# Transformer block with sparse attention, gated mixing and product-key expert layer

A Trainium2 kernel in Tile, and a series of changes to it. Each change is traced through the code, then its result is given.

The first phase normalises 512 tokens, runs projections as three-term split matmuls on TensorE, applies top-k masked attention and a gated spatial branch, and leaves the second normalised input in `hh` and `hl`. The second phase picks expert keys with `top16` and `choose`, writes dense gates for the first 384 tokens to `gd` in 24 chunks, and computes expert activations ahead, some kept in `stash` and some spilled to `ad`. The last loop runs over 128 groups of experts: it multiplies an activation tile by its gates on VectorE, splits the product, and accumulates against a split group of `v_rows` into six PSUM tiles. The last 128 tokens instead gather their chosen rows with `gather` and accumulate into `h2l`. Rotating tile slots, and the recorded reads and writes of each tile, order loads, splits, matmuls and reuse.

## The inputs

The reference program's inputs, by name, type and shape:

~~~text
x: float32 [1, 512, 1024]
positions: int32 [1, 512]
norm1_g: float32 [1, 1024]
w_in: float32 [1, 1024, 4164]
v_norm_g: float32 [1, 512]
v_norm_b: float32 [1, 512]
spatial_w: float32 [1, 4, 128, 128]
spatial_b: float32 [1, 4, 128]
kv_norm_g: float32 [1, 256]
w_uk: float32 [1, 256, 128]
w_uv: float32 [1, 256, 128]
q_norm_g: float32 [1, 128]
k_norm_g: float32 [1, 128]
w_a_out: float32 [1, 512, 1024]
w_b_out: float32 [1, 512, 1024]
w_o: float32 [1, 1024, 1024]
norm2_g: float32 [1, 1024]
peer_wq: float32 [1, 1024, 2048]
peer_subkeys: float32 [1, 8, 2, 128, 128]
peer_u: float32 [1, 16384, 1024]
peer_v: float32 [1, 16384, 1024]
~~~

## The kernel

This version passes the check below.

~~~python
import math
from contextlib import ExitStack, nullcontext
import concourse.bass as bass
import concourse.tile as tile
from concourse import mybir
from concourse.masks import make_identity
from concourse._compat import with_exitstack
F32 = mybir.dt.float32
F32R = mybir.dt.float32r
F16 = mybir.dt.float16
I32 = mybir.dt.int32
U32 = mybir.dt.uint32
AF = mybir.ActivationFunctionType
ALU = mybir.AluOpType
AX = mybir.AxisListType
PSUM = bass.MemoryType.PSUM
DRAM = bass.MemoryType.DRAM
P = 128
S = 512
D = 1024
NB = S // P
KC = D // P
NH = 4
HD = 128
IH = 4
ID = 64
LAT = 256
PH = 8
PK = 16
EPS = 1e-6
ATT_SCALE = HD ** -0.5
NEG = -1e30
FILL = -3.0e38
MARK = -3.4e38
CO = {}
_o = 0
for _n, _w in (("inv", 16), ("vg", 512), ("vb", 512), ("kvg", 256),
               ("qg", 128), ("kg", 128), ("sb", 512)):
    CO[_n] = (_o, _o + _w)
    _o += _w
NCST = _o
TWO_PI = 2.0 * math.pi
def _trim(v, bits):
    m, e = math.frexp(v)
    return math.ldexp(math.floor(m * (1 << bits)) / (1 << bits), e)
PI1 = _trim(TWO_PI, 11)
PI2 = _trim(TWO_PI - PI1, 11)
PI3 = TWO_PI - PI1 - PI2
@with_exitstack
def kernel_body(ctx: ExitStack, tc: tile.TileContext, x, pos, cst, wtok, wsm, wcol, wkv, spt,
                             wab, wo, wq, skt, g1b, g2b, u_rows, ut, v_rows, out, dbg=None):
    nc = tc.nc
    V, G, A, T, SY = nc.vector, nc.gpsimd, nc.scalar, nc.tensor, nc.sync
    const = ctx.enter_context(tc.tile_pool(name="const", bufs=1))
    wp = ctx.enter_context(tc.tile_pool(name="wp", bufs=3))
    dram = ctx.enter_context(tc.tile_pool(name="dram", bufs=1, space=DRAM))
    ident = const.tile([P, P], F32, name="ident")
    make_identity(nc, ident)
    def c(n):
        a, b = CO[n]
        return cs[:, a:b]
    RAW = 3
    NSG = 10
    TK = 12
    NW = 8
    def load_w(src, wp=wp, raws=RAW):
        raw = wp.tile([P, D], F32, name="wraw", tag="wraw", bufs=raws)
        hi = wp.tile([P, D], F32R, name="whi", tag="whi")
        lo = wp.tile([P, D], F32R, name="wlo", tag="wlo")
        SY.dma_start(raw, src)
        A.copy(hi, raw)
        V.tensor_tensor(lo, raw, hi.bitcast(F32), ALU.subtract)
        return hi, lo
    def mm3(ps, lh, ll, rh, rl, start, stop):
        T.matmul(ps, lh, rh, start=start, stop=False)
        T.matmul(ps, lh, rl, start=False, stop=False)
        return T.matmul(ps, ll, rh, start=False, stop=stop)
    half = const.tile([P, 16], F32, name="half")
    G.memset(half, -0.5)
    def rstd(pool, ss, n, w, name):
        v = pool.tile([P, w], F32, name=name + "v", tag=f"rs_v{w}")
        r = pool.tile([P, w], F32, name=name + "r", tag=f"rs_r{w}")
        t = pool.tile([P, w], F32, name=name + "t", tag=f"rs_t{w}")
        V.tensor_scalar(v, ss, 1.0 / n, EPS, ALU.mult, ALU.add)
        G.tensor_tensor(r, v, half[:, :w], ALU.pow)
        if w == 1:
            V.scalar_tensor_tensor(t, r, v, r, ALU.mult, ALU.mult)
        else:
            V.tensor_tensor(t, r, r, ALU.mult)
            V.tensor_tensor(t, t, v, ALU.mult)
        V.tensor_scalar(t, t, -0.5, 1.5, ALU.mult, ALU.add)
        V.tensor_tensor(r, r, t, ALU.mult)
        return r
    def norm_block(pool, psp, b, row, gain, hi, lo, xs):
        ss = pool.tile([P, 1], F32, name="ss")
        if b % 2:
            V.tensor_tensor_reduce(out=xs, in0=row, in1=row, scale=1.0, scalar=0.0, op0=ALU.mult, op1=ALU.add,
                                   accum_out=ss)
        else:
            A.activation(xs, row, AF.Square, accum_out=ss)
        r = rstd(pool, ss, D, 1, "n")
        V.scalar_tensor_tensor(xs, row, r, gain, ALU.mult, ALU.mult)
        bs = slice(b * P, (b + 1) * P)
        for k0 in range(0, KC, 4):
            ps = psp.tile([P, 4, P], F32, name="ps_tr", tag="mm")
            for k in range(4):
                T.transpose(ps[:, k, :], xs[:, (k0 + k) * P:(k0 + k + 1) * P], ident)
            A.copy(hi[:, k0:k0 + 4, bs], ps)
            V.tensor_tensor(lo[:, k0:k0 + 4, bs], ps, hi[:, k0:k0 + 4, bs].bitcast(F32), ALU.subtract)
    hy = ctx.enter_context(tc.tile_pool(name="hy", bufs=1))
    acts = []
    ND = S - P
    def expert_mm(ps, hi, lo, c0, c1):
        for k in range(KC):
            kk = slice(k * P, (k + 1) * P)
            mm3(ps[:, c0:c1], hi[:, kk], lo[:, kk], hh[:, k, c0:c1], hl[:, k, c0:c1], k == 0, k == KC - 1)
    NMM = 5
    with ExitStack() as c1:
        mm = c1.enter_context(tc.tile_pool(name="mm", bufs=NMM, space=PSUM))
        sm = c1.enter_context(tc.tile_pool(name="sm", bufs=8 - NMM, space=PSUM))
        tp = c1.enter_context(tc.tile_pool(name="tp", bufs=1, side="right"))
        sgp = c1.enter_context(tc.tile_pool(name="sgp", bufs=NSG, side="right"))
        yh = hy.tile([P, KC, S], F32R, name="yh", tag="th")
        yl = hy.tile([P, KC, S], F32R, name="yl", tag="tl")
        yah, yal, ybh, ybl = yh[:, :4], yl[:, :4], yh[:, 4:], yl[:, 4:]
        xh = tp.tile([P, KC, S], F32R, name="xh", tag="th")
        xl = tp.tile([P, KC, S], F32R, name="xl", tag="tl")
        def tok_group(src, lhs_h, lhs_l, name, keep=None, done=None, finish=None):
            ps = [mm.tile([P, S], F32, name=f"{name}{b}", tag="mm") for b in range(NB)]
            def part(kp, b, hi, lo):
                bs = slice(b * P, (b + 1) * P)
                for kk in range(2):
                    k = 2 * kp + kk
                    ks = slice(kk * 512, (kk + 1) * 512)
                    mm3(ps[b], lhs_h[:, k, bs], lhs_l[:, k, bs], hi[:, ks], lo[:, ks], k == 0, k == KC - 1)
            if keep is None:
                for kp in range(4):
                    hi, lo = load_w(src(kp))
                    for b in range(NB):
                        part(kp, b, hi, lo)
            else:
                ws = [load_w(src(kp), keep, 2) for kp in range(4)]
                for b in range(NB):
                    for kp in range(4):
                        part(kp, b, *ws[kp])
                    if done and 0 < b < NB - 1:
                        done(b - 1, ps[b - 1])
                if done:
                    finish(ps)
            return ps
        cos = tp.tile([P, NB, 16], F32, name="cos")
        sin = tp.tile([P, NB, 16], F32, name="sin")
        with tc.tile_pool(name="xin", bufs=4, reuse_waits="tile") as xp:
            g1c = tp.tile([P, KC], F32, name="g1c")
            ssx = tp.tile([P, NB], F32, name="ssx")
            ws = []
            ps_ck = [mm.tile([P, S], F32, name=f"pt2{b}", tag="mm") for b in range(NB)]
            def ck_part(kp, b):
                hi, lo = ws[kp]
                bs = slice(b * P, (b + 1) * P)
                for kk in range(2):
                    k = 2 * kp + kk
                    ks = slice(kk * 512, (kk + 1) * 512)
                    mm3(ps_ck[b], xh[:, k, bs], xl[:, k, bs], hi[:, ks], lo[:, ks], k == 0, k == KC - 1)
            PARTS = ((), ((0, 0), (0, 1)), ((1, 0), (1, 1), (0, 2), (1, 2)),
                     ((2, 0), (2, 1), (2, 2), (0, 3), (1, 3), (2, 3), (3, 0), (3, 1), (3, 2), (3, 3)))
            xts = []
            for b in range(NB):
                xt = xp.tile([P, D], F32, name="xt")
                SY.dma_start(xt, x[b * P:(b + 1) * P, :])
                xts.append(xt)
                if b == 0:
                    SY.dma_start(g1c, g1b)
                bs = slice(b * P, (b + 1) * P)
                for k0 in range(0, KC, 4):
                    ps = sm.tile([P, 4, P], F32, name="ps_tr", tag="sm")
                    for k in range(4):
                        T.transpose(ps[:, k, :], xt[:, (k0 + k) * P:(k0 + k + 1) * P], ident)
                    for k in range(k0, k0 + 4):
                        sq_after = A.activation(xh[:, k, bs], ps[:, k - k0, :], AF.Copy, scale=g1c[:, k:k + 1])
                    for k in range(k0, k0 + 4):
                        V.scalar_tensor_tensor(xl[:, k, bs], ps[:, k - k0, :], g1c[:, k:k + 1],
                                               xh[:, k, bs].bitcast(F32), ALU.mult, ALU.subtract)
                ws.append(load_w(wtok[8 + b], xp, 2))
                for kp, bb in PARTS[b]:
                    ck_part(kp, bb)
            junk = xp.tile([P, D], F32, name="junk", bufs=1)
            with tc.issue_after(sq_after.ins):
                for b in range(NB):
                    A.activation(junk, xts[b], AF.Square, accum_out=ssx[:, b:b + 1])
            rx = rstd(tp, ssx, D, NB, "x")
            ones = xp.tile([P, P], F32, name="ones", bufs=1)
            G.memset(ones, 1.0)
            rxb = tp.tile([P, S], F32, name="rxb")
            pr = sm.tile([P, S], F32, name="prx", tag="sm")
            for b in range(NB):
                dr = xp.tile([P, P], F32, name="dr", bufs=2)
                V.tensor_scalar(dr, ident, rx[:, b:b + 1], None, ALU.mult)
                T.matmul(pr[:, b * P:(b + 1) * P], ones, dr, start=True, stop=True)
            A.copy(rxb, pr)
            with tc.tile_pool(name="rp", bufs=1) as rp:
                pi = rp.tile([P, NB], I32, name="pi")
                SY.dma_start(pi, pos)
                inv = rp.tile([P, 16], F32, name="inv")
                SY.dma_start(inv, cst[:, :16])
                pf = rp.tile([P, NB], F32, name="pf")
                V.tensor_copy(pf, pi)
                n_ = [0]
                def tmp():
                    n_[0] += 1
                    return rp.tile([P, NB * 16], F32, name=f"rt{n_[0]}")
                MAGIC = 1.5 * 2.0 ** 23
                def rne(src, scale):
                    t = tmp()
                    V.tensor_scalar(t, src, scale, None, ALU.mult)
                    V.tensor_scalar(t, t, MAGIC, MAGIC, ALU.add, ALU.subtract)
                    return t
                def sub_mul(xx, k, cc):
                    t = tmp()
                    V.scalar_tensor_tensor(t, k, -cc, xx, ALU.mult, ALU.add)
                    return t
                def reduce(xx):
                    k = rne(xx, 1.0 / TWO_PI)
                    return sub_mul(sub_mul(sub_mul(xx, k, PI1), k, PI2), k, PI3)
                ang = tmp()
                V.tensor_tensor(ang.rearrange("p (b i) -> p b i", b=NB),
                                pf.unsqueeze(2).to_broadcast([P, NB, 16]),
                                inv.unsqueeze(1).to_broadcast([P, NB, 16]), ALU.mult)
                a2 = rne(ang, 2.0 ** -20)
                rem = sub_mul(ang, a2, 2.0 ** 20)
                a1 = rne(rem, 2.0 ** -9)
                a0 = sub_mul(rem, a1, 2.0 ** 9)
                acc = reduce(a0)
                for k, p2 in ((a1, 9), (a2, 20)):
                    m = math.fmod(2.0 ** p2, TWO_PI)
                    if m > math.pi:
                        m -= TWO_PI
                    mh = math.copysign(_trim(abs(m), 11), m)
                    t = tmp()
                    V.tensor_scalar(t, k, mh, None, ALU.mult)
                    t = reduce(t)
                    t = sub_mul(t, k, -(m - mh))
                    t2 = tmp()
                    V.tensor_tensor(t2, acc, t, ALU.add)
                    acc = t2
                acc = reduce(acc)
                lim = 3.1415925
                V.tensor_scalar(acc, acc, lim, -lim, ALU.min, ALU.max)
                A.activation(sin.rearrange("p b i -> p (b i)"), acc, AF.Sin)
                neg = tmp()
                V.tensor_scalar(neg, acc, -1.0, None, ALU.mult)
                V.tensor_tensor(neg, neg, acc, ALU.min)
                V.tensor_scalar(neg, neg, math.pi / 2, None, ALU.add)
                A.activation(cos.rearrange("p b i -> p (b i)"), neg, AF.Sin)
        att = c1.enter_context(ExitStack())
        pp = att.enter_context(tc.tile_pool(name="pp", bufs=1, reuse_waits="tile"))
        sc = att.enter_context(tc.tile_pool(name="sc", bufs=2, reuse_waits="tile"))
        cs = pp.tile([P, NCST], F32, name="cs")
        SY.dma_start(cs, cst)
        spw = pp.tile([P, 4, P], F32, name="spw")
        SY.dma_start(spw, spt)
        G.affine_select(spw, spw, pattern=[[0, 4], [1, P]], compare_op=ALU.is_ge, fill=0.0, base=0,
                        channel_multiplier=-1)
        wkvs = pp.tile([P, 2, 256], F32, name="wkvs")
        SY.dma_start(wkvs, wkv)
        ps = ps_ck
        ck = [sc.tile([P, S], F32, name=f"ck{b}", tag="tk", bufs=TK) for b in range(NB)]
        for b in range(NB):
            if b % 2:
                A.activation(ck[b], ps[b], AF.Copy, scale=rx[:, b:b + 1])
            else:
                V.tensor_scalar(ck[b], ps[b], rx[:, b:b + 1], None, ALU.mult)
        NS = 68
        smr = wp.tile([P, D], F32, name="wraw", tag="wraw", bufs=RAW)
        smh = wp.tile([P, D], F32R, name="whi", tag="whi")
        sml = wp.tile([P, D], F32R, name="wlo", tag="wlo")
        SY.dma_start(smr[:, :KC * NS], wsm)
        A.copy(smh[:, :KC * NS], smr[:, :KC * NS])
        V.tensor_tensor(sml[:, :KC * NS], smr[:, :KC * NS], smh[:, :KC * NS].bitcast(F32), ALU.subtract)
        kiw = [pp.tile([P, NS], F32, name=f"kiw{b}") for b in range(NB)]
        pk = sm.tile([P, S], F32, name="pk", tag="sm")
        for k in range(KC):
            ks = slice(k * NS, (k + 1) * NS)
            mm3(pk[:NS], smh[:, ks], sml[:, ks], xh[:, k, :], xl[:, k, :], k == 0, k == KC - 1)
        kw = sc.tile([NS, S], F32, name="kw", tag="w", bufs=NW)
        A.copy(kw, pk[:NS])
        pk = sm.tile([P, S], F32, name="pk2", tag="sm")
        for b in range(NB):
            T.transpose(pk[:, b * P:b * P + NS], kw[:, b * P:(b + 1) * P], ident[:NS, :NS])
        for b in range(NB):
            A.activation(kiw[b], pk[:, b * P:b * P + NS], AF.Copy, scale=rx[:, b:b + 1])
        def rope(t, b, nh, w, half):
            v = t.rearrange("p (h w) -> p h w", h=nh)
            x1, x2 = v[:, :, :half], v[:, :, half:2 * half]
            st = 16 // half
            cc = cos[:, b, ::st].unsqueeze(1).to_broadcast([P, nh, half])
            ss = sin[:, b, ::st].unsqueeze(1).to_broadcast([P, nh, half])
            ts = [sc.tile([P, 64], F32, name=f"rp{i}", tag=f"rp{i}")[:, :nh * half]
                  .rearrange("p (h w) -> p h w", h=nh) for i in range(4)]
            V.tensor_tensor(ts[0], x1, cc, ALU.mult)
            V.tensor_tensor(ts[1], x2, ss, ALU.mult)
            V.tensor_tensor(ts[2], x2, cc, ALU.mult)
            V.tensor_tensor(ts[3], x1, ss, ALU.mult)
            V.tensor_tensor(x1, ts[0], ts[1], ALU.subtract)
            V.tensor_tensor(x2, ts[2], ts[3], ALU.add)
        kit = pp.tile([ID, S], F32, name="kit")
        qit = [None] + [pp.tile([ID, IH, P], F32, name=f"qit{b}") for b in range(1, NB)]
        pkt = sm.tile([P, S], F32, name="pkt", tag="sm")
        for b in range(NB):
            rope(kiw[b][:, :ID], b, 1, ID, 8)
            rope(ck[b][:, 256:512], b, IH, ID, 8)
            T.transpose(pkt[:ID, b * P:(b + 1) * P], kiw[b][:, :ID], ident)
        A.copy(kit, pkt[:ID, :])
        for b in range(1, NB):
            pq = sm.tile([P, S], F32, name="pq", tag="sm")
            for h in range(IH):
                T.transpose(pq[:ID, h * P:(h + 1) * P], ck[b][:, 256 + h * ID:256 + (h + 1) * ID], ident)
            A.copy(qit[b], pq[:ID, :].rearrange("p (h t) -> p h t", h=IH))
        madd = []
        for b in range(NB):
            n = (b + 1) * P
            m = pp.tile([P, n], F32, name=f"madd{b}")
            madd.append(m)
            if b == 0:
                G.memset(m, 0.0)
                G.affine_select(m, m, pattern=[[-1, P]], compare_op=ALU.is_ge, fill=NEG, base=0,
                                channel_multiplier=1)
                continue
            s = m
            for h in range(IH):
                pl = sm.tile([P, S], F32, name="pl", tag="sm")
                T.matmul(pl[:, :n], qit[b][:, h, :], kit[:, :n], start=True, stop=True)
                rl = sc.tile([P, S], F32, name="rl", tag="w", bufs=NW)[:, :n]
                A.activation(rl, pl[:, :n], AF.Relu, scale=ID ** -0.5 * IH ** -0.5)
                w = kiw[b][:, ID + h:ID + h + 1]
                if h == 0:
                    V.tensor_scalar(s, rl, w, None, ALU.mult)
                else:
                    V.scalar_tensor_tensor(s, rl, w, s, ALU.mult, ALU.add)
            dg = s[:, b * P:n]
            G.affine_select(dg, dg, pattern=[[-1, P]], compare_op=ALU.is_ge, fill=FILL, base=0, channel_multiplier=1)
        kT = pp.tile([P, S], F32, name="kT")
        vv = pp.tile([P, NB, P], F32, name="vv")
        cnT = [sc.tile([P, S], F32, name=f"cnT{k}", tag="w", bufs=NW) for k in range(2)]
        ss = sc.tile([P, NB], F32, name="ss_ckv", tag="ss1")
        for b in range(NB):
            sq = sc.tile([P, 256], F32, name="sqc", tag="sqc")
            A.activation(sq, ck[b][:, :256], AF.Square, accum_out=ss[:, b:b + 1])
        rc = rstd(sc, ss, LAT, NB, "c")
        for b in range(NB):
            V.scalar_tensor_tensor(ck[b][:, :256], ck[b][:, :256], rc[:, b:b + 1], c("kvg"), ALU.mult, ALU.mult)
        for k in range(2):
            pc = sm.tile([P, S], F32, name="pc", tag="sm")
            for b in range(NB):
                T.transpose(pc[:, b * P:(b + 1) * P], ck[b][:, k * P:(k + 1) * P], ident)
            A.copy(cnT[k], pc)
        kk_ = []
        ss = sc.tile([P, NB], F32, name="ss_k", tag="ss1")
        for b in range(NB):
            pk = sm.tile([P, S], F32, name="pkv", tag="sm")
            for k in range(2):
                T.matmul(pk[:, :256], cnT[k][:, b * P:(b + 1) * P], wkvs[:, k, :], start=k == 0, stop=k == 1)
            kb = pp.tile([P, P], F32, name=f"kb{b}")
            A.copy(kb, pk[:, :P])
            V.tensor_copy(vv[:, b, :], pk[:, P:256])
            sq = sc.tile([P, 256], F32, name="sqc", tag="sqc")
            A.activation(sq[:, :P], kb, AF.Square, accum_out=ss[:, b:b + 1])
            kk_.append(kb)
        rk = rstd(sc, ss, HD, NB, "k")
        pkt = sm.tile([P, S], F32, name="pkt2", tag="sm")
        for b in range(NB):
            V.scalar_tensor_tensor(kk_[b], kk_[b], rk[:, b:b + 1], c("kg"), ALU.mult, ALU.mult)
            rope(kk_[b], b, 1, HD, 16)
            T.transpose(pkt[:, b * P:(b + 1) * P], kk_[b], ident)
        A.copy(kT, pkt)
        ps = tok_group(lambda kp: wtok[4 + kp], xh, xl, "pt1")
        qs = [sc.tile([P, S], F32, name=f"qs{b}", tag="tk", bufs=TK) for b in range(NB)]
        ssq = sc.tile([P, NB * NH], F32, name="ss_q", tag="ss16")
        for b in range(NB):
            if b % 2:
                A.activation(qs[b], ps[b], AF.Copy, scale=rx[:, b:b + 1])
            else:
                V.tensor_scalar(qs[b], ps[b], rx[:, b:b + 1], None, ALU.mult)
            sq = sc.tile([P, S], F32, name="sqq", tag="w", bufs=NW)
            for h in range(NH):
                hs = slice(h * HD, (h + 1) * HD)
                A.activation(sq[:, hs], qs[b][:, hs], AF.Square, accum_out=ssq[:, b * NH + h:b * NH + h + 1])
        rq = rstd(sc, ssq, HD, NB * NH, "q")
        for b in range(NB):
            for h in range(NH):
                qv = qs[b][:, h * HD:(h + 1) * HD]
                V.scalar_tensor_tensor(qv, qv, rq[:, b * NH + h:b * NH + h + 1], c("qg"), ALU.mult, ALU.mult)
            rope(qs[b], b, NH, HD, 16)
            pq = sm.tile([P, S], F32, name="pq2", tag="sm")
            for h in range(NH):
                T.transpose(pq[:, h * P:(h + 1) * P], qs[b][:, h * HD:(h + 1) * HD], ident)
            A.copy(qs[b], pq)
        ps = tok_group(lambda kp: wtok[kp], xh, xl, "pt0")
        vs = [sc.tile([P, S], F32, name=f"vs{b}", tag="tk", bufs=TK) for b in range(NB)]
        mv = sc.tile([P, NB, 2], F32, name="mv")
        for b in range(NB):
            A.activation(vs[b], ps[b], AF.Gelu_apprx_tanh, scale=rx[:, b:b + 1])
            st = sc.tile([P, 6], F32, name="st")
            V.bn_stats(st, vs[b])
            V.bn_aggr(mv[:, b, :], st)
        var = sc.tile([P, NB], F32, name="var")
        V.tensor_copy(var, mv[:, :, 1])
        rv = rstd(sc, var, 1, NB, "v")
        for b in range(NB):
            V.scalar_tensor_tensor(vs[b], vs[b], mv[:, b, 0:1], c("vg"), ALU.subtract, ALU.mult)
            V.scalar_tensor_tensor(vs[b], vs[b], rv[:, b:b + 1], c("vb"), ALU.mult, ALU.add)
        for b in range(1, NB):
            s = madd[b]
            for r in range(16):
                m8 = sc.tile([P, 8], F32, name="m8", tag="m8")
                V.max(m8, s)
                V.match_replace(s, m8, s, MARK)
            V.tensor_scalar(s, s, MARK, NEG, ALU.not_equal, ALU.mult)
        def col_tile(i):
            hi, lo = load_w(wcol[i])
            ps = mm.tile([P, S], F32, name=f"pcol{i}", tag="mm")
            for k in range(KC):
                ks = slice(k * P, (k + 1) * P)
                mm3(ps, hi[:, ks], lo[:, ks], xh[:, k, :], xl[:, k, :], k == 0, k == KC - 1)
            return ps
        def put_split(hi, lo, src):
            A.copy(hi, src)
            V.tensor_tensor(lo, src, hi.bitcast(F32), ALU.subtract)
        for g in range(4):
            ps = col_tile(g)
            ug = sc.tile([P, S], F32, name="ug", tag="w", bufs=NW)
            V.tensor_tensor(ug, ps, rxb, ALU.mult)
            A.activation(ug, ug, AF.Gelu_apprx_tanh)
            pz = sm.tile([P, S], F32, name="pz", tag="sm")
            for b in range(NB):
                T.matmul(pz[:, b * P:(b + 1) * P], vs[b][:, g * P:(g + 1) * P], spw[:, g, :], start=True, stop=True)
            sbg = c("sb")[:, g * P:(g + 1) * P].unsqueeze(1).to_broadcast([P, NB, P])
            t = sc.tile([P, S], F32, name="zt", tag="w", bufs=NW)
            V.tensor_tensor(t.rearrange("p (b t) -> p b t", b=NB), pz.rearrange("p (b t) -> p b t", b=NB), sbg, ALU.add)
            V.tensor_tensor(t, t, ug, ALU.mult)
            put_split(yah[:, g, :], yal[:, g, :], t)
        def attend(b):
            n = (b + 1) * P
            ph = []
            for h in range(NH):
                pa = sm.tile([P, S], F32, name="pa", tag="sm")
                T.matmul(pa[:, :n], qs[b][:, h * P:(h + 1) * P], kT[:, :n], start=True, stop=True)
                t = sc.tile([P, S], F32, name="at", tag="w", bufs=NW)[:, :n]
                mx = sc.tile([P, 4], F32, name="mx", tag="mx", bufs=4)
                V.tensor_tensor_reduce(out=t, in0=pa[:, :n], in1=madd[b], scale=1.0, scalar=FILL, op0=ALU.add,
                                       op1=ALU.max, accum_out=mx[:, 0:1])
                V.tensor_scalar(mx[:, 1:2], mx[:, 0:1], -ATT_SCALE, None, ALU.mult)
                A.activation(t, t, AF.Exp, bias=mx[:, 1:2], scale=ATT_SCALE, accum_out=mx[:, 2:3])
                V.reciprocal(mx[:, 3:4], mx[:, 2:3])
                A.activation(t, t, AF.Copy, scale=mx[:, 3:4])
                ph.append(t)
            pts = []
            for k in range(b + 1):
                pt = sm.tile([P, S], F32, name="ptr", tag="sm")
                for h in range(NH):
                    T.transpose(pt[:, h * P:(h + 1) * P], ph[h][:, k * P:(k + 1) * P], ident)
                pT = sc.tile([P, S], F32, name="pT", tag="w", bufs=NW)
                A.copy(pT, pt)
                pts.append(pT)
            py = sm.tile([P, S], F32, name="py", tag="sm")
            for k in range(b + 1):
                T.matmul(py, vv[:, k, :], pts[k], start=k == 0, stop=k == b)
            bs = slice(b * P, (b + 1) * P)
            pyv = py.rearrange("p (h t) -> p h t", h=NH)
            A.copy(ybh[:, :, bs], pyv)
            V.tensor_tensor(ybl[:, :, bs], pyv, ybh[:, :, bs].bitcast(F32), ALU.subtract)
        sg = {}
        def gate_tile(i):
            ps = col_tile(4 + i)
            t = sgp.tile([P, S], F32, name=f"sg{i}", tag="sg")
            V.tensor_tensor(t, ps, rxb, ALU.mult)
            A.activation(t, t, AF.Tanh, scale=0.5)
            sg[i] = t
        def out_tile(p, rh, rl):
            hi, lo = load_w(wab[p])
            for n in range(2):
                ps = mm.tile([P, S], F32, name="pwo", tag="mm")
                for g in range(4):
                    ks = slice((4 * n + g) * P, (4 * n + g + 1) * P)
                    mm3(ps, hi[:, ks], lo[:, ks], rh[:, g, :], rl[:, g, :], g == 0, g == 3)
                t = sg[2 * p + n]
                V.scalar_tensor_tensor(t, t, 1.0, ps, ALU.add, ALU.mult)
        for b in range(NB):
            attend(b)
        for p in range(4):
            gate_tile(2 * p)
            gate_tile(2 * p + 1)
            out_tile(p, yah, yal)
        for i in range(8, NSG):
            gate_tile(i)
        att.close()
        spp = ctx.enter_context(tc.tile_pool(name="spp", bufs=1, reuse_waits="tile"))
        h2l = spp.tile([P, D], F32, name="h2l")
        h2c = ExitStack()
        h2d = h2c.enter_context(tc.tile_pool(name="h2d", bufs=1, reuse_waits="tile")).tile([P, NB - 1, D], F32, name="h2d")
        h2 = [h2d[:, b, :] for b in range(NB - 1)] + [h2l]
        sc = c1.enter_context(tc.tile_pool(name="sc2", bufs=2, side="right", reuse_waits="tile"))
        wo2 = c1.enter_context(tc.tile_pool(name="wo2", bufs=4, reuse_waits="tile"))
        mh = tp.tile([P, KC, S], F32R, name="mh", tag="th")
        ml = tp.tile([P, KC, S], F32R, name="ml", tag="tl")
        for p in range(4, 8):
            out_tile(p, ybh, ybl)
            for i in (2 * p - 8, 2 * p - 7):
                t = sg[i]
                V.tensor_tensor(t, t, sg[8 + i], ALU.add)
                A.activation(mh[:, i, :], t, AF.Copy, scale=0.5)
                V.scalar_tensor_tensor(ml[:, i, :], t, 0.5, mh[:, i, :].bitcast(F32), ALU.mult, ALU.subtract)
            for i in range(len(sg), min(16, len(sg) + 2)):
                gate_tile(i)
        for b in range(NB):
            SY.dma_start(h2[b], x[b * P:(b + 1) * P, :])
        g2t = sc.tile([P, D], F32, name="g2t", bufs=1)
        SY.dma_start(g2t, g2b)
        hn3 = spp.tile([P, D], F32, name="hn3")
        hh = hy.tile([P, KC, S], F32R, name="hh", tag="th")
        hl = hy.tile([P, KC, S], F32R, name="hl", tag="tl")
        hd = dram.tile([P, NB - 1, D], F32, name="hd")
        for hf in range(2):
            def done(b, ps):
                hv = h2[b][:, hf * 512:(hf + 1) * 512]
                V.tensor_tensor(hv, hv, ps, ALU.add)
                if hf:
                    xs = hn3 if b == NB - 1 else sc.tile([P, D], F32, name="xs")
                    norm_block(sc, mm, b, h2[b], g2t, hh, hl, xs)
            def finish(ps):
                w = [load_w(ut[j]) for j in range(2)]
                pa = [mm.tile([P, S], F32, name="pa0", tag="mm") for j in range(2)]
                expert_mm(pa[0], *w[0], 0, 2 * P)
                done(NB - 2, ps[NB - 2])
                expert_mm(pa[1], *w[1], 0, 2 * P)
                done(NB - 1, ps[NB - 1])
                for j in range(2):
                    expert_mm(pa[j], *w[j], 2 * P, ND)
                for j in range(2):
                    t = spp.tile([P, ND], F32, name=f"act{j}")
                    A.activation(t, pa[j][:, :ND], AF.Gelu_apprx_tanh)
                    acts.append(t)
            ps = tok_group(lambda kp: wo[hf * 4 + kp], mh, ml, f"po{hf}_", wo2 if hf else None, done, finish)
            if not hf:
                for b in range(NB):
                    done(b, ps[b])
        SY.dma_start(hd, h2d)
    TC = 16
    TO = 8
    NCH = ND // TC
    JG = 8
    AHEAD = 100
    KEPT = 28
    EARLY = 2
    GS = 2.0 ** 15
    gd = dram.tile([P, NCH, P, TC], F32, name="gd")
    psa = ctx.enter_context(tc.tile_pool(name="psa", bufs=2, space=PSUM, side="right"))
    h2c.close()
    dots = spp.tile([P, P], F32, name="dots")
    coef = spp.tile([P, P], F32, name="coef")
    gate3 = spp.tile([P, P], F32, name="gate3")
    eid = spp.tile([P, P], I32, name="eid")
    gat = ctx.enter_context(tc.tile_pool(name="gat", bufs=3, reuse_waits="tile"))
    ad = dram.tile([AHEAD - KEPT, P, ND], F32, name="ad")
    spill = ctx.enter_context(tc.tile_pool(name="spill", bufs=2, reuse_waits="tile"))
    stash = ctx.enter_context(tc.tile_pool(name="stash", bufs=KEPT - 1, reuse_waits="tile"))
    def expert_in(j):
        hi, lo = load_w(ut[j])
        ps = psa.tile([P, S], F32, name="pa", tag="pa")
        expert_mm(ps, hi, lo, 0, ND)
        if KEPT <= j < AHEAD:
            a = spill.tile([P, ND], F32, name="actd")
            A.activation(a, ps[:, :ND], AF.Gelu_apprx_tanh)
            A.dma_start(ad[j - KEPT], a)
            return None
        a = stash.tile([P, ND], F32, name="act")
        A.activation(a, ps[:, :ND], AF.Gelu_apprx_tanh)
        return a
    def gather(table, s):
        t = gat.tile([P, D], F32, name="gt", tag="gt")
        G.indirect_dma_start(out=t, out_offset=None, in_=table,
                             in_offset=bass.IndirectOffsetOnAxis(ap=eid[:, s:s + 1], axis=0))
        return t
    def sparse_in(s):
        t = gather(u_rows, s)
        V.tensor_tensor_reduce(out=t, in0=t, in1=hn3, scale=1.0, scalar=0.0, op0=ALU.mult, op1=ALU.add,
                               accum_out=dots[:, s:s + 1])
        if s % PK == PK - 1:
            hs = slice(s - PK + 1, s + 1)
            A.activation(coef[:, hs], dots[:, hs], AF.Gelu_apprx_tanh)
            V.tensor_tensor(coef[:, hs], coef[:, hs], gate3[:, hs], ALU.mult)
    def sparse_out(s):
        t = gather(v_rows, s)
        V.scalar_tensor_tensor(h2l, t, coef[:, s:s + 1], h2l, ALU.mult, ALU.add)
    n_in = 0
    def ahead(n, sparse=True):
        nonlocal n_in
        for _ in range(min(n, AHEAD - len(acts))):
            acts.append(expert_in(len(acts)))
            if sparse and len(acts) % EARLY == 0:
                sparse_in(n_in)
                n_in += 1
    with ExitStack() as c2:
        sm = c2.enter_context(tc.tile_pool(name="sm2", bufs=3, space=PSUM))
        gp = c2.enter_context(tc.tile_pool(name="gp", bufs=3, space=PSUM))
        kp = c2.enter_context(tc.tile_pool(name="kp", bufs=1, reuse_waits="tile"))
        iota_i = kp.tile([P, P], I32, name="iota_i")
        G.iota(iota_i, pattern=[[1, P]], base=0, channel_multiplier=0)
        iota = kp.tile([P, P], F16, name="iota")
        V.tensor_copy(iota, iota_i)
        it16 = iota[:, :PK]
        order = [NB - 1] + list(range(NB - 1))
        top_s = [kp.tile([P, PH, 2, PK], F32, name=f"top_s{b}") for b in range(NB)]
        top_i = [kp.tile([P, PH, 2, PK], U32, name=f"top_i{b}") for b in range(NB)]
        def top16(vals, idx, src):
            V.max(vals[:, :8], src)
            V.max_index(idx[:, :8], vals[:, :8], src)
            V.match_replace(src, vals[:, :8], src, MARK)
            V.max(vals[:, 8:], src)
            V.max_index(idx[:, 8:], vals[:, 8:], src)
        with tc.tile_pool(name="kq", bufs=2, reuse_waits="tile") as kq:
            sk = kq.tile([P, 16, P], F32, name="sk", bufs=1)
            SY.dma_start(sk, skt)
            for h in range(PH):
                subs = []
                for p in range(2):
                    hp = 2 * h + p
                    hi, lo = load_w(wq[hp])
                    ps = psa.tile([P, S], F32, name="pq", tag="pa")
                    for k in range(KC):
                        kk = slice(k * P, (k + 1) * P)
                        mm3(ps, hi[:, kk], lo[:, kk], hh[:, k, :], hl[:, k, :], k == 0, k == KC - 1)
                    qt = kq.tile([P, S], F32, name="qt")
                    A.copy(qt, ps)
                    pu = sm.tile([P, S], F32, name="psub", tag="sm")
                    for b in range(NB):
                        T.matmul(pu[:, b * P:(b + 1) * P], qt[:, b * P:(b + 1) * P], sk[:, hp, :], start=True,
                                 stop=True)
                    sub = kq.tile([P, S], F32, name="sub", bufs=6)
                    A.copy(sub, pu)
                    subs.append(sub)
                for b in order:
                    for p in range(2):
                        top16(top_s[b][:, h, p, :], top_i[b][:, h, p, :], subs[p][:, b * P:(b + 1) * P])
        ks = c2.enter_context(tc.tile_pool(name="ks", bufs=2, reuse_waits="tile"))
        gs = c2.enter_context(tc.tile_pool(name="gs", bufs=2, reuse_waits="tile"))
        iob = gs.tile([P, TO // 2, P, 2], F16, name="iob", bufs=1)
        V.tensor_copy(iob, iota.unsqueeze(1).unsqueeze(3).to_broadcast([P, TO // 2, P, 2]))
        chp = c2.enter_context(tc.tile_pool(name="chp", bufs=2, reuse_waits="tile"))
        oh = c2.enter_context(tc.tile_pool(name="oh", bufs=2, reuse_waits="tile"))
        RECT = ((0, 1, 16, 0), (1, 3, 8, 16), (4, 4, 4, 40), (8, 8, 1, 56))
        def choose(b):
            cand = ks.tile([P, PH, 64], F32, name="cand", bufs=1)
            for a0, na, nb, o in RECT:
                V.tensor_tensor(cand[:, :, o:o + na * nb].rearrange("p h (a b) -> p h a b", a=na),
                                top_s[b][:, :, 0, a0:a0 + na].unsqueeze(3).to_broadcast([P, PH, na, nb]),
                                top_s[b][:, :, 1, :nb].unsqueeze(2).to_broadcast([P, PH, na, nb]), ALU.add)
            best = ks.tile([P, PH, PK], F32, name="best")
            bpos = ks.tile([P, PH, PK], U32, name="bpos")
            for h in range(PH):
                top16(best[:, h, :], bpos[:, h, :], cand[:, h, :])
            ti = ks.tile([P, PH, 2, PK], F16, name="ti")
            V.tensor_copy(ti, top_i[b])
            p_ = bpos.rearrange("p h k -> p (h k)")
            p8 = ks.tile([P, P], U32, name="p8")
            p4 = ks.tile([P, P], U32, name="p4")
            V.tensor_scalar(p8, p_, 3, None, ALU.logical_shift_right)
            V.tensor_scalar(p4, p_, 2, None, ALU.logical_shift_right)
            qa = ks.tile([P, P], F32, name="qa")
            qb = ks.tile([P, P], F32, name="qb")
            t = ks.tile([P, P], F32, name="qt4")
            V.tensor_scalar(qa, p8, -1.0, 0.0, ALU.add, ALU.max)
            V.scalar_tensor_tensor(qa, p4, -6.0, qa, ALU.add, ALU.max)
            V.scalar_tensor_tensor(qa, p_, -48.0, qa, ALU.add, ALU.max)
            V.tensor_scalar(qb, qa, 8.0, 8.0, ALU.mult, ALU.add)
            V.scalar_tensor_tensor(qb, qa, 16.0, qb, ALU.mult, ALU.min)
            V.tensor_scalar(t, qa, 4.0, 24.0, ALU.mult, ALU.add)
            V.tensor_tensor(qb, qb, t, ALU.min)
            V.scalar_tensor_tensor(qb, qa, 48.0, qb, ALU.add, ALU.min)
            V.tensor_tensor(qb, p_, qb, ALU.subtract)
            ij = []
            for p, q in ((0, qa), (1, qb)):
                eq = ks.tile([P, P, PK], F16, name="eq", bufs=1)
                V.tensor_tensor(eq, q.unsqueeze(2).to_broadcast([P, P, PK]),
                                it16.unsqueeze(1).to_broadcast([P, P, PK]), ALU.is_equal)
                ev = eq.rearrange("p (h k) n -> p h k n", h=PH)
                V.tensor_tensor(ev, ev, ti[:, :, p, :].unsqueeze(2).to_broadcast([P, PH, PK, PK]), ALU.mult)
                for w in (8, 4, 2):
                    V.tensor_tensor(eq[:, :, :w], eq[:, :, :w], eq[:, :, w:2 * w], ALU.add)
                r = ks.tile([P, P], F32, name=f"key{p}")
                V.tensor_tensor(r, eq[:, :, 0], eq[:, :, 1], ALU.add)
                ij.append(r)
            g = ks.tile([P, PH, PK], F32, name="gate")
            V.tensor_tensor(g, best, best[:, :, 0:1].to_broadcast([P, PH, PK]), ALU.subtract)
            A.activation(g, g, AF.Exp)
            sg = ks.tile([P, PH], F32, name="gsum")
            V.tensor_reduce(sg, g, AX.X, ALU.add)
            V.reciprocal(sg, sg)
            V.tensor_tensor(g, g, sg.unsqueeze(2).to_broadcast([P, PH, PK]), ALU.mult)
            return ij[0], ij[1], g.rearrange("p h k -> p (h k)")
        ki, kj, g = choose(NB - 1)
        V.tensor_copy(gate3, g)
        V.scalar_tensor_tensor(eid, ki, float(P), kj, ALU.mult, ALU.add)
        for b in range(NB - 1):
            ahead(2)
            tr = []
            for n, src in enumerate(choose(b)):
                pt = sm.tile([P, S], F32, name="pgt", tag="sm")
                T.transpose(pt[:, :P], src, ident)
                t = gs.tile([P, P], F32 if n == 2 else F16, name=f"tr{n}")
                A.activation(t, pt[:, :P], AF.Copy, scale=GS if n == 2 else 1.0)
                tr.append(t)
            jT, iT, gT = tr[1], tr[0], tr[2]
            ghi = gs.tile([P, P], F16, name="ghi")
            V.tensor_copy(ghi, gT)
            glo = gs.tile([P, P], F16, name="glo")
            V.tensor_tensor(glo, gT, ghi, ALU.subtract)
            for cc in range(P // TC):
                ch = chp.tile([P, P, TC], F32, name="ch")
                for to in range(0, TC, TO):
                    t0 = cc * TC + to
                    ahead(1)
                    def over(a):
                        return (a[:, t0:t0 + TO].rearrange("p (g u) -> p g u", u=2).unsqueeze(2)
                                .to_broadcast([P, TO // 2, P, 2]))
                    jb, ib, o1, o2 = (oh.tile([P, TO // 2, P, 2], F16, name=n) for n in ("jb", "ib", "o1", "o2"))
                    V.tensor_tensor(jb, iob, over(jT), ALU.is_equal)
                    V.tensor_tensor(ib, iob, over(iT), ALU.is_equal)
                    V.tensor_tensor(o1, ib, over(ghi), ALU.mult)
                    V.tensor_tensor(o2, ib, over(glo), ALU.mult)
                    for t4 in range(0, TO, 4):
                        pg = gp.tile([P, 4, P], F32, name="pg")
                        for u in range(4):
                            for o in (o1, o2):
                                q = (t4 + u) // 2
                                T.matmul(pg[:, u, :], jb[:, q, :, u % 2], o[:, q, :, u % 2], start=o is o1,
                                         stop=o is o2)
                        A.activation(ch[:, :, to + t4:to + t4 + 4].rearrange("p i t -> p t i"), pg, AF.Copy,
                                     scale=1.0 / GS)
                A.dma_start(gd[:, b * (P // TC) + cc], ch)
        ahead(P)
    with ExitStack() as c3:
        yp = c3.enter_context(tc.tile_pool(name="yp", bufs=1, space=PSUM))
        gr = [c3.enter_context(tc.tile_pool(name="gr0", bufs=1, reuse_waits="tile"))]
        wv = c3.enter_context(tc.tile_pool(name="wv", bufs=2, reuse_waits="tile"))
        gr.append(c3.enter_context(tc.tile_pool(name="gr1", bufs=1, reuse_waits="tile")))
        cp = c3.enter_context(tc.tile_pool(name="cp", bufs=3, reuse_waits="tile"))
        ys = [[yp.tile([P, 512], F32, name=f"y{b}_{hf}") for hf in range(2)] for b in range(NB - 1)]
        vt = v_rows.rearrange("(i j) d -> i j d", j=P)
        todo = [(sparse_in, s) for s in range(n_in, P)] + [(sparse_out, s) for s in range(P)]
        n_todo, n_load, done = len(todo), 2 * P - AHEAD - 2, [0, 0]
        def feed():
            done[0] += 1
            while done[1] < n_todo and done[1] * n_load < n_todo * done[0]:
                f, s = todo[done[1]]
                f(s)
                done[1] += 1
        vq = []
        def load_v(n):
            while len(vq) < min(n, P):
                vq.append(load_w(vt[len(vq)], wv, 4))
        def load_g(i):
            t = gr[i % 2].tile([P, NCH, JG, TC], F32, name="gg", tag="gg")
            for c0, c1 in ((0, NCH - 1), (NCH - 1, NCH)) if i == 0 else ((0, NCH),):
                SY.dma_start(t[:, c0:c1], gd[:, c0:c1, i * JG:(i + 1) * JG, :])
            return t
        gt0 = load_g(0)
        load_v(2)
        for j in range(P):
            if j % JG == 0:
                gt = load_g(j // JG) if j else gt0
                if j + JG == P:
                    hr = gr[P // JG % 2].tile([P, NB - 1, D], F32, name="hr", tag="gg")
                    SY.dma_start(hr, hd)
            room = max(KEPT - 5 - max(0, KEPT - j), 0) + max(0, j - AHEAD)
            while len(acts) < min(P, AHEAD + min(room, (P - AHEAD) * (j + 1) // (P - 4))):
                acts.append(expert_in(len(acts)))
                feed()
            if acts[j] is None:
                acts[j] = stash.tile([P, ND], F32, name="act")
                SY.dma_start(acts[j], ad[j - KEPT])
            load_v(j + 1)
            hi, lo = vq[j]
            pr = cp.tile([P, ND], F32, name="pr", bufs=2)
            V.tensor_tensor(pr.rearrange("p (c t) -> p c t", c=NCH), acts[j].rearrange("p (c t) -> p c t", c=NCH),
                            gt[:, :, j % JG, :], ALU.mult)
            ph = cp.tile([P, ND], F32R, name="ph")
            pl = cp.tile([P, ND], F32R, name="pl")
            A.copy(ph, pr)
            V.tensor_tensor(pl, pr, ph.bitcast(F32), ALU.subtract)
            for b in range(NB - 1):
                bs = slice(b * P, (b + 1) * P)
                for hf in range(2):
                    ds = slice(hf * 512, (hf + 1) * 512)
                    with tc.issue_after(last_mm.ins) if j == P - 1 and (b or hf) else nullcontext():
                        last_mm = mm3(ys[b][hf], ph[:, bs], pl[:, bs], hi[:, ds], lo[:, ds], j == 0, j == P - 1)
            feed()
        SY.dma_start(out[(NB - 1) * P:, :], h2l)
        for b in range(NB - 1):
            for hf in range(2):
                hv = hr[:, b, hf * 512:(hf + 1) * 512]
                V.tensor_tensor(hv, hv, ys[b][hf], ALU.add)
                SY.dma_start(out[b * P:(b + 1) * P, hf * 512:(hf + 1) * 512], hv)
def _layout(inputs):
    import numpy as np
    f = {k: np.asarray(v) for k, v in inputs.items()}
    for k in f:
        if k not in ("x", "positions"):
            f[k] = f[k][0]
    w_in = f["w_in"]
    def tok(w):
        return w.reshape(4, 2, P, 512).transpose(0, 2, 1, 3).reshape(4, P, D)
    def col(w):
        n = w.shape[1] // P
        return w.reshape(KC, P, n, P).transpose(2, 1, 0, 3).reshape(n, P, D)
    def bc(a):
        return np.broadcast_to(a.reshape(1, -1), (P, a.size))
    inv = np.array([500000.0 ** (-2.0 * i / 32) for i in range(16)], np.float64).astype(np.float32)
    cst = np.concatenate([
        bc(inv), bc(f["v_norm_g"]), bc(f["v_norm_b"]),
        bc(f["kv_norm_g"]), bc(f["q_norm_g"]), bc(f["k_norm_g"]), bc(f["spatial_b"])], axis=1)
    a = {
        "x": f["x"].reshape(S, D),
        "g1b": f["norm1_g"].reshape(KC, P).T,
        "g2b": bc(f["norm2_g"]),
        "pos": f["positions"].reshape(NB, P).T,
        "cst": cst,
        "wtok": np.concatenate([tok(w_in[:, 512:1024]), tok(w_in[:, 1024:1536]), tok(w_in[:, 1536:2048])]),
        "wsm": w_in[:, 2048:2116].reshape(KC, P, 68).transpose(1, 0, 2).reshape(P, KC * 68),
        "wcol": np.concatenate([col(w_in[:, :512]), col(w_in[:, 2116:])]),
        "wkv": np.concatenate([f["w_uk"], f["w_uv"]], axis=1).reshape(2, P, 256).transpose(1, 0, 2),
        "spt": f["spatial_w"].transpose(2, 0, 1),
        "wab": np.concatenate([w.reshape(4, P, 4, 2, P).transpose(2, 1, 3, 0, 4).reshape(4, P, D)
                               for w in (f["w_a_out"], f["w_b_out"])]),
        "wo": np.concatenate([tok(f["w_o"][:, :512]), tok(f["w_o"][:, 512:])]),
        "wq": col(f["peer_wq"]),
        "skt": f["peer_subkeys"].reshape(16, P, P).transpose(2, 0, 1),
        "u_rows": f["peer_u"],
        "ut": f["peer_u"].reshape(P, P, KC, P).transpose(0, 3, 2, 1).reshape(P, P, D),
        "v_rows": f["peer_v"],
    }
    return {k: np.ascontiguousarray(v) for k, v in a.items()}
_NAMES = ["x", "pos", "cst", "wtok", "wsm", "wcol", "wkv", "spt", "wab", "wo", "wq", "skt", "g1b", "g2b", "u_rows", "ut", "v_rows"]
def kernel(**inputs):
    import numpy as _np
    import concourse.bacc as _bacc
    from concourse.bass_utils import run_bass_kernel_spmd as _run
    nc = _bacc.Bacc("TRN2", target_bir_lowering=False, num_devices=1)
    laid = _layout(inputs)
    arrays, args = {}, []
    for name in _NAMES:
        a = laid[name]
        arrays[f"in_{name}"] = a
        args.append(nc.dram_tensor(f"in_{name}", a.shape, mybir.dt.from_np(a.dtype), kind="ExternalInput").ap())
    args.append(nc.dram_tensor("out_0", (S, D), F32, kind="ExternalOutput").ap())
    with tile.TileContext(nc, schedule_with_timeline_sim=True) as tc:
        kernel_body(tc, *args)
    r = _run(nc, [arrays], core_ids=[0])
    return r.results[0]["out_0"].reshape(1, S, D)
~~~

## The check

Each version is built for the chip and then run in the instruction-level simulator with its race detector on. The run must end, and the outputs must be finite and agree with the reference within bounds. A version can fail by a data race (a PSUM bank conflict among them), a semaphore race, a deadlock, NaN or inf, wrong values, a read of memory that it has not written, or a refusal by the build. The simulator fills memory that was never written with NaN and refuses most reads of bytes that still belong to an earlier tile. Tile gives a tile its slot at its first write; tiles of one tag take their slots in the order in which the code first writes them, while other ready work may be reordered; a deadlock over slots is found when the kernel is built.

## Change 1, to the kernel above

This one passes the check and is taken as given; some later changes start from it.

~~~diff
--- before.py
+++ after.py
@@ -65,9 +65,11 @@
     NW = 8
     def load_w(src, wp=wp, raws=RAW):
         raw = wp.tile([P, D], F32, name="wraw", tag="wraw", bufs=raws)
+        SY.dma_start(raw, src)
+        return split_w(raw, wp)
+    def split_w(raw, wp=wp):
         hi = wp.tile([P, D], F32R, name="whi", tag="whi")
         lo = wp.tile([P, D], F32R, name="wlo", tag="wlo")
-        SY.dma_start(raw, src)
         A.copy(hi, raw)
         V.tensor_tensor(lo, raw, hi.bitcast(F32), ALU.subtract)
         return hi, lo
@@ -550,7 +552,7 @@
     NCH = ND // TC
     JG = 8
     AHEAD = 100
-    KEPT = 28
+    KEPT = 40
     EARLY = 2
     GS = 2.0 ** 15
     gd = dram.tile([P, NCH, P, TC], F32, name="gd")
@@ -563,9 +565,15 @@
     gat = ctx.enter_context(tc.tile_pool(name="gat", bufs=3, reuse_waits="tile"))
     ad = dram.tile([AHEAD - KEPT, P, ND], F32, name="ad")
     spill = ctx.enter_context(tc.tile_pool(name="spill", bufs=2, reuse_waits="tile"))
-    stash = ctx.enter_context(tc.tile_pool(name="stash", bufs=KEPT - 1, reuse_waits="tile"))
+    stash = ctx.enter_context(tc.tile_pool(name="stash", bufs=1, reuse_waits="tile"))
+    big = [stash.tile([P, 3, ND], F32, name=f"st{i}") for i in range((KEPT - 1) // 3)]
+    free = [t[:, a, :] for t in big for a in range(3)]
+    pre = {}
+    for i, t in enumerate(big):
+        pre[len(acts) + 3 * i] = t.rearrange("p a t -> p (a t)")[:, :D]
+        SY.dma_start(pre[len(acts) + 3 * i], ut[len(acts) + 3 * i])
     def expert_in(j):
-        hi, lo = load_w(ut[j])
+        hi, lo = split_w(pre[j]) if j in pre else load_w(ut[j])
         ps = psa.tile([P, S], F32, name="pa", tag="pa")
         expert_mm(ps, hi, lo, 0, ND)
         if KEPT <= j < AHEAD:
@@ -573,7 +581,7 @@
             A.activation(a, ps[:, :ND], AF.Gelu_apprx_tanh)
             A.dma_start(ad[j - KEPT], a)
             return None
-        a = stash.tile([P, ND], F32, name="act")
+        a = free.pop(0)
         A.activation(a, ps[:, :ND], AF.Gelu_apprx_tanh)
         return a
     def gather(table, s):
@@ -642,7 +650,7 @@
                 for b in order:
                     for p in range(2):
                         top16(top_s[b][:, h, p, :], top_i[b][:, h, p, :], subs[p][:, b * P:(b + 1) * P])
-        ks = c2.enter_context(tc.tile_pool(name="ks", bufs=2, reuse_waits="tile"))
+        ks = c2.enter_context(tc.tile_pool(name="ks", bufs=1, reuse_waits="tile"))
         gs = c2.enter_context(tc.tile_pool(name="gs", bufs=2, reuse_waits="tile"))
         iob = gs.tile([P, TO // 2, P, 2], F16, name="iob", bufs=1)
         V.tensor_copy(iob, iota.unsqueeze(1).unsqueeze(3).to_broadcast([P, TO // 2, P, 2]))
@@ -662,13 +670,12 @@
             ti = ks.tile([P, PH, 2, PK], F16, name="ti")
             V.tensor_copy(ti, top_i[b])
             p_ = bpos.rearrange("p h k -> p (h k)")
-            p8 = ks.tile([P, P], U32, name="p8")
-            p4 = ks.tile([P, P], U32, name="p4")
+            cv = cand.rearrange("p h c -> p (h c)")
+            p8, p4, qa, qb = (cv[:, i * P:(i + 1) * P] for i in range(4))
+            p8, p4 = p8.bitcast(U32), p4.bitcast(U32)
+            t = p8.bitcast(F32)
             V.tensor_scalar(p8, p_, 3, None, ALU.logical_shift_right)
             V.tensor_scalar(p4, p_, 2, None, ALU.logical_shift_right)
-            qa = ks.tile([P, P], F32, name="qa")
-            qb = ks.tile([P, P], F32, name="qb")
-            t = ks.tile([P, P], F32, name="qt4")
             V.tensor_scalar(qa, p8, -1.0, 0.0, ALU.add, ALU.max)
             V.scalar_tensor_tensor(qa, p4, -6.0, qa, ALU.add, ALU.max)
             V.scalar_tensor_tensor(qa, p_, -48.0, qa, ALU.add, ALU.max)
@@ -723,7 +730,8 @@
                     def over(a):
                         return (a[:, t0:t0 + TO].rearrange("p (g u) -> p g u", u=2).unsqueeze(2)
                                 .to_broadcast([P, TO // 2, P, 2]))
-                    jb, ib, o1, o2 = (oh.tile([P, TO // 2, P, 2], F16, name=n) for n in ("jb", "ib", "o1", "o2"))
+                    jb, ib, o1, o2 = (oh.tile([P, TO // 2, P, 2], F16, name=n, bufs=1 if n == "ib" else 2)
+                                      for n in ("jb", "ib", "o1", "o2"))
                     V.tensor_tensor(jb, iob, over(jT), ALU.is_equal)
                     V.tensor_tensor(ib, iob, over(iT), ALU.is_equal)
                     V.tensor_tensor(o1, ib, over(ghi), ALU.mult)
@@ -742,7 +750,7 @@
     with ExitStack() as c3:
         yp = c3.enter_context(tc.tile_pool(name="yp", bufs=1, space=PSUM))
         gr = [c3.enter_context(tc.tile_pool(name="gr0", bufs=1, reuse_waits="tile"))]
-        wv = c3.enter_context(tc.tile_pool(name="wv", bufs=2, reuse_waits="tile"))
+        wv = c3.enter_context(tc.tile_pool(name="wv", bufs=4, reuse_waits="tile"))
         gr.append(c3.enter_context(tc.tile_pool(name="gr1", bufs=1, reuse_waits="tile")))
         cp = c3.enter_context(tc.tile_pool(name="cp", bufs=3, reuse_waits="tile"))
         ys = [[yp.tile([P, 512], F32, name=f"y{b}_{hf}") for hf in range(2)] for b in range(NB - 1)]
@@ -758,7 +766,9 @@
         vq = []
         def load_v(n):
             while len(vq) < min(n, P):
-                vq.append(load_w(vt[len(vq)], wv, 4))
+                raw = wv.tile([P, D], F32, name="vraw")
+                SY.dma_start(raw, vt[len(vq)])
+                vq.append(split_w(raw))
         def load_g(i):
             t = gr[i % 2].tile([P, NCH, JG, TC], F32, name="gg", tag="gg")
             for c0, c1 in ((0, NCH - 1), (NCH - 1, NCH)) if i == 0 else ((0, NCH),):
@@ -777,13 +787,15 @@
                 acts.append(expert_in(len(acts)))
                 feed()
             if acts[j] is None:
-                acts[j] = stash.tile([P, ND], F32, name="act")
+                acts[j] = free.pop(0)
                 SY.dma_start(acts[j], ad[j - KEPT])
             load_v(j + 1)
             hi, lo = vq[j]
             pr = cp.tile([P, ND], F32, name="pr", bufs=2)
             V.tensor_tensor(pr.rearrange("p (c t) -> p c t", c=NCH), acts[j].rearrange("p (c t) -> p c t", c=NCH),
                             gt[:, :, j % JG, :], ALU.mult)
+            if j > 1:
+                free.append(acts[j])
             ph = cp.tile([P, ND], F32R, name="ph")
             pl = cp.tile([P, ND], F32R, name="pl")
             A.copy(ph, pr)
~~~

## Change 2, on top of change 1

~~~diff
--- before.py
+++ after.py
@@ -750,7 +750,7 @@
     with ExitStack() as c3:
         yp = c3.enter_context(tc.tile_pool(name="yp", bufs=1, space=PSUM))
         gr = [c3.enter_context(tc.tile_pool(name="gr0", bufs=1, reuse_waits="tile"))]
-        wv = c3.enter_context(tc.tile_pool(name="wv", bufs=4, reuse_waits="tile"))
+        wv = c3.enter_context(tc.tile_pool(name="wv", bufs=2, reuse_waits="tile"))
         gr.append(c3.enter_context(tc.tile_pool(name="gr1", bufs=1, reuse_waits="tile")))
         cp = c3.enter_context(tc.tile_pool(name="cp", bufs=3, reuse_waits="tile"))
         ys = [[yp.tile([P, 512], F32, name=f"y{b}_{hf}") for hf in range(2)] for b in range(NB - 1)]
~~~

The change lowers `bufs` of the pool `wv`, which holds the `vraw` tiles, from four to two. Two things are to be checked: whether each `vraw` slot is released by both readers in `split_w` without waiting on anything behind the load that next needs it, and whether `gr1` and `cp`, opened after `wv`, take over memory only once its earlier users have finished.

`wv` holds only the tag `vraw`. `load_v(2)` loads rows 0 and 1 before the loop; from j = 2 iteration j loads row j into the slot of row j − 2. That slot's readers, `A.copy(hi, raw)` and the subtract into `lo`, were emitted directly behind the load of row j − 2. They need `whi` and `wlo` slots from `wp`, three per tag, held by the third weight pair before them: row j − 4 or older, or an expert. The matmuls on those pairs are all emitted ahead of the load of row j, so each wait points backwards and no circle forms.

The pool shrinks by 8,192 bytes, so `gr1` and `cp` start lower, over memory of the pools closed with `c2`. `gr1` is first written by `load_g(1)`, `cp` by the first `pr`, which reads `gt0`. Both loads of gates read all 24 chunks of `gd`. Each chunk comes from `ch`, filled from matmuls on `jb`, `o1` and `o2`, built from the transposed results of `choose`. That chain contains the last uses in `ks`, `gs`, `chp` and `oh`, so the new writes come after them.

Verdict: it passes the check.

Result: the version passed the check.

## Change 3, on top of change 1

~~~diff
--- before.py
+++ after.py
@@ -572,6 +572,11 @@
     for i, t in enumerate(big):
         pre[len(acts) + 3 * i] = t.rearrange("p a t -> p (a t)")[:, :D]
         SY.dma_start(pre[len(acts) + 3 * i], ut[len(acts) + 3 * i])
+    n_slot = 0
+    def slot():
+        nonlocal n_slot
+        n_slot += 1
+        return big[(n_slot - 1) // 3 % len(big)][:, (n_slot - 1) % 3, :]
     def expert_in(j):
         hi, lo = split_w(pre[j]) if j in pre else load_w(ut[j])
         ps = psa.tile([P, S], F32, name="pa", tag="pa")
@@ -581,7 +586,7 @@
             A.activation(a, ps[:, :ND], AF.Gelu_apprx_tanh)
             A.dma_start(ad[j - KEPT], a)
             return None
-        a = free.pop(0)
+        a = slot()
         A.activation(a, ps[:, :ND], AF.Gelu_apprx_tanh)
         return a
     def gather(table, s):
~~~

The change makes `expert_in` take its activation slot from a new counter-driven function `slot`, while the reload from `ad` still uses `free.pop(0)`. Two things are to be checked: whether `slot` and `free` never hand out the same part of `big` while it holds an activation still to be read, and whether each `pre` row is read before `slot` gives out its tile.

`free` starts with all 39 parts of `big`, and `expert_in` no longer removes any. Experts 2 to 39 take parts 0 to 37 from `slot`. In the last loop expert 100 takes part 38 at j = 6, and at j = 8 the counter wraps: expert 101 gets part 0, whose old content `acts[2]` was read at j = 2. Its own reader is the multiply of iteration 101.

At j = 40 `acts[40]` is None, and `free.pop(0)` returns the first list entry, part 0. `SY.dma_start(acts[j], ad[j - KEPT])` loads expert 40 over expert 101. At j = 79 the 40th pop returns part 0 again, appended after j = 2, and loads expert 79. At j = 101 the multiply therefore combines expert 79's activations with expert 101's gates. Recorded dependencies order these accesses as written, so nothing stops the overwrite.

The `pre` rows hold: call 2 + 3i splits its row before `slot` gives out `big[i][:, 0, :]`, and the activation depends on that split. The sums in `ys` for the first 384 tokens are wrong.

Verdict: it gives wrong values.

Result: the version gave wrong values.

~~~text
output 0 (1, 512, 1024): relative error 1.569e-01 (under 2e-2 is asked for); farthest at (0, 8, 567): 15.278670310974121 for -57.419105529785156
~~~

## Change 4, to the kernel above

~~~diff
--- before.py
+++ after.py
@@ -642,7 +642,7 @@
                 for b in order:
                     for p in range(2):
                         top16(top_s[b][:, h, p, :], top_i[b][:, h, p, :], subs[p][:, b * P:(b + 1) * P])
-        ks = c2.enter_context(tc.tile_pool(name="ks", bufs=2, reuse_waits="tile"))
+        ks = c2.enter_context(tc.tile_pool(name="ks", bufs=1, reuse_waits="tile"))
         gs = c2.enter_context(tc.tile_pool(name="gs", bufs=2, reuse_waits="tile"))
         iob = gs.tile([P, TO // 2, P, 2], F16, name="iob", bufs=1)
         V.tensor_copy(iob, iota.unsqueeze(1).unsqueeze(3).to_broadcast([P, TO // 2, P, 2]))
~~~

The change lowers `bufs` of the pool `ks`, which holds the tiles of `choose`, from two to one. Two things are to be checked: whether `key0`, `key1` and `gate` from one call of `choose` have all their readers placed ahead of the next call's writes, and whether every other `ks` tile can be released before its tag is first written again.

After `choose(NB - 1)`, the lines `V.tensor_copy(gate3, g)` and `V.scalar_tensor_tensor(eid, ki, float(P), kj, ALU.mult, ALU.add)` read `gate`, `key0` and `key1`, and both precede the loop. For b = 0 to 2, `enumerate(choose(b))` finishes the call before three `T.transpose(pt[:, :P], src, ident)` read its results. `pt` rotates over three slots of `sm`, freed by the `A.activation` into `tr0` to `tr2`; those have two slots, and the slots that b = 2 needs were last read by the end of the chunk loop of b = 0. Every reader thus stands, with all it waits for, ahead of the next call.

`cand` and `eq` already had one buffer. The second `eq` of a call waits for the add into `r` that ends the first. The nine other tags are taken once per call, and their last readers are inside it: `p8` and `p4` feed `qa`, `qt4` and `bpos` feed `qb`, `qa` and `qb` feed `eq`, `ti` feeds the multiply on `ev`, `best` feeds `gate`, and `gsum` feeds its scaling. None waits on a later call, so one slot per tag suffices.

Verdict: it passes the check.

Result: the version passed the check.
